# A change to a kernel

A Trainium2 kernel in raw Bass. Each change is traced through the code before it is run; then its result is given, and at the end why.

## The inputs

From the reference program:

~~~python
D_MODEL = 1024
BATCH = 1
SEQ = 128
DEPTH = 2
DEC_BATCH = 1
DEC_SEQ = 512
PAST_LEN = 128
GRID_W = 64
EPS = 1e-6
ROPE_BASE = 10000.0
Q_BLOCK = 128
N_BRANCH = 4
BRANCH_W = D_MODEL // 4
NA_HEADS = 4
NA_HEAD_DIM = 64
NA_KH = 8
NA_KW = 16
MLA_HEADS = 4
MLA_NOPE = 64
MLA_ROPE = 32
MLA_V = 64
MLA_Q_RANK = 384
MLA_KV_RANK = 256
DF_HEADS = 4
DF_HD = 32
DF_V = 64
SSM_HEADS = 4
SSM_P = 64
SSM_GROUPS = 2
SSM_N = 64
SSM_CONV = 3
SSM_CHUNK = 128
SSM_CONV_DIM = SSM_HEADS * SSM_P + 2 * SSM_GROUPS * SSM_N
N_EXPERTS = 16
EXPERT_FF = 1024
CAP_FACTOR = 2
IN_WIDTHS = (NA_HEADS * NA_HEAD_DIM, NA_HEADS * NA_HEAD_DIM, NA_HEADS * NA_HEAD_DIM,
             MLA_Q_RANK, MLA_KV_RANK, MLA_ROPE,
             DF_HEADS * 2 * DF_HD, DF_HEADS * 2 * DF_HD, DF_HEADS * DF_V,
             SSM_HEADS * SSM_P, SSM_HEADS * SSM_P, SSM_GROUPS * SSM_N, SSM_GROUPS * SSM_N, 2 * SSM_HEADS,
             N_BRANCH * D_MODEL)
IN_WIDTH = sum(IN_WIDTHS)
~~~

The reference program's inputs, by name, type and shape:

~~~text
x_prompt: float32 [1, 128, 1024]
x_sample: float32 [1, 512, 1024]
cache_na_k: float32 [1, 2, 128, 4, 64]
cache_na_v: float32 [1, 2, 128, 4, 64]
cache_mla_ckv: float32 [1, 2, 128, 256]
cache_mla_krope: float32 [1, 2, 128, 32]
cache_df_k: float32 [1, 2, 128, 4, 2, 32]
cache_df_v: float32 [1, 2, 128, 4, 64]
state_ssm: float32 [1, 2, 2, 4, 64, 64]
c: float32 [1, 1024]
c_ctx: float32 [1024]
mod_w: float32 [2, 1024, 6144]
mod_b: float32 [2, 6144]
norm1_g: float32 [2, 1024]
norm2_g: float32 [2, 1024]
w_in: float32 [2, 1024, 7080]
na_rel_bias: float32 [2, 4, 15, 31]
mla_q_norm_g: float32 [2, 384]
mla_kv_norm_g: float32 [2, 256]
mla_w_uq: float32 [2, 384, 384]
mla_w_ukv: float32 [2, 256, 512]
df_lambda: float32 [2, 4, 32]
df_subln_g: float32 [2, 64]
ssm_conv_w: float32 [2, 3, 512]
ssm_conv_b: float32 [2, 512]
ssm_dt_bias: float32 [2, 2, 4]
ssm_a_log: float32 [2, 2, 4]
ssm_d: float32 [2, 4]
ssm_norm_g: float32 [2, 256]
w_branch: float32 [2, 4, 256, 1024]
w_out: float32 [2, 1024, 1024]
router_w: float32 [2, 1024, 16]
exp_w_gate: float32 [2, 16, 1024, 1024]
exp_w_up: float32 [2, 16, 1024, 1024]
exp_w_down: float32 [2, 16, 1024, 1024]
final_norm_g: float32 [1024]
~~~

## The kernel

This version passes the check below. Parts that the changes do not touch are left out, as marked.

~~~python
import math
from contextlib import ExitStack, contextmanager
import numpy as np
import concourse.bass as bass
from concourse import mybir
F32 = mybir.dt.float32
F32R = mybir.dt.float32r
ALU = mybir.AluOpType
ACT = mybir.ActivationFunctionType
AXX = mybir.AxisListType.X
P = 128
D = 1024
KD = D // P
SAMPLE, PROMPT, CTX = 512, 128, 128
T = SAMPLE + PROMPT
NT = T // P
# ... lines 17 to 23 left out
NE = 16
FF = 1024
CAP_S, CAP_P = 2 * SAMPLE // NE, 2 * PROMPT // NE
SLOTS = CAP_S + CAP_P
# ... lines 28 to 35 left out
class Count:
    def __init__(self, sem):
        self.sem, self.n = sem, 0
# ... lines 39 to 42 left out
    def link(self, eng, ins):
        self.mark(ins)
        eng.wait_ge(self.sem, self.n)
class Load:
    def __init__(self, sem):
        self.sem, self.n = sem, 0
# ... lines 49 to 55 left out
def stage(nc, tag):
    with ExitStack() as own:
        sems = []
        def sem(name):
            s = own.enter_context(nc.semaphore(name + tag))
            sems.append(s.num)
            return s
        def sb(name, shape, dt=F32):
            return own.enter_context(nc.sbuf_tensor(name + tag, shape, dt))
# ... lines 65 to 69 left out
def layer_row(ap, layer):
    names = " ".join(f"d{i}" for i in range(len(ap.shape) - 1))
    first, rest = ("d0", names.split(" ", 1)[1] if " " in names else "")
# ... lines 73 to 75 left out
C_ID, C_LE, C_GE, C_ROT, C_BLK, C_ONE, C_SLOT, C_WIN = 0, 128, 256, 384, 512, 640, 768, 768 + SLOTS + 1
# ... lines 77 to 87 left out
K_NA, K_DF, K_CKV, K_KR, K_N = 0, 2, 4, 6, 7
# ... lines 89 to 92 left out
def build(nc, io):
    with ExitStack() as whole:
        def sb(name, shape, dt=F32):
            return whole.enter_context(nc.sbuf_tensor(name, shape, dt))
        g = {}
        g["ps"] = whole.enter_context(nc.psum_tensor("ps", [P, 8, 512], F32))
        g["cst"] = sb("cst", [P, C_END])
# ... lines 100 to 108 left out
        g["xe_loaded"] = [whole.enter_context(nc.semaphore(f"xe_loaded{i}")) for i in range(2)]
        g["rows_added"] = whole.enter_context(nc.semaphore("rows_added"))
        for name, slots in (("in_raw_loaded", 2), ("expert_raw_loaded", 4)):
            g[name] = [whole.enter_context(nc.semaphore(f"{name}{i}")) for i in range(slots)]
# ... lines 113 to 118 left out
        for layer in range(DEPTH):
# ... lines 120 to 148 left out
                tensor(moe, "rows", [SLOTS, NE], mybir.dt.uint32)
                tensor(moe, "weight", [SLOTS, NE])
                tensor(moe, "last_rows", [SLOTS, 1])
                tensor(moe, "pos", [P, NT, NE])
# ... lines 153 to 162 left out
IN_RAW, EXPERT_RAW = [P, 2, KD, 2 * P + 4], [P, 4, KD, 512]
# ... lines 164 to 172 left out
def load_expert(sp, io, g, layer, e, matrix, half, slot):
    src = io[("exp_w_gate", "exp_w_up", "exp_w_down")[matrix]][bass.ds(layer, 1)]
    src = src[:, e:e + 1] if isinstance(e, int) else src[:, bass.ds(e, 1)]
    columns = slice(half * 512, (half + 1) * 512)
    sp.dma_start(g["expert_raw"][:, slot], src.rearrange("l e (k p) n -> p (l e k) n", p=P)[:, :, columns]).then_inc(
        g["expert_raw_loaded"][slot], 16)
class Spread:
    def __init__(self, g, name, sem, tile):
        self.g, self.tile = g, tile
        self.sums_done, self.ms_ready, self.root_ready, self.rstd_ready, self.spread_done = (
            sem(name + k) for k in ("_sums_done", "_ms_ready", "_root_ready", "_rstd_ready", "_spread_done"))
    def sums(self, pe, k, square):
# ... lines 185 to 188 left out
        if k == KD - 1:
            last.then_inc(self.sums_done, 1)
# ... lines 191 to 194 left out
        act.activation(self.tile[:, 0:1], self.g["cst"][:, C_ONE:C_ONE + 1], table)
# ... lines 196 to 198 left out
    def mean(self, v):
        v.wait_ge(self.sums_done, 1)
        v.tensor_scalar(self.tile[:], self.g["ps"][:, 6, 0:QW], 32.0 * 32.0 / D, 32.0 * 32.0 * EPS, ALU.mult, ALU.add).then_inc(self.ms_ready, 1)
# ... lines 202 to 206 left out
        last = pe.matmul(spread_place(g)[:, q], g["cst"][32 * q:32 * q + 32, C_ONE:C_ONE + P], tile[32 * q:32 * q + 32], start=True, stop=True)
# ... lines 208 to 212 left out
def begin(nc, io, g):
    cond, silu, vec, x, h = g["cond"], g["silu"], g["vec"], g["x"], g["h"]
    with stage(nc, "") as (block, sem, sb):
        th = sb("cond_tanh", [P, KD, 2])
        th2 = sb("cond_tanh_gated", [P, KD, 2])
        raw = sb("begin_mod_raw", [P, MOD_A, KD, 512])
        part = Modulation(io, g, 0, "begin", sem, sb, 0, MOD_A, 512, [raw[:, i] for i in range(MOD_A)], 0, MOD_A)
        norm1 = Spread(g, "begin", sem, sb("begin_rms", [P, QW]))
        cond_loaded, vec_loaded, cst_loaded, x_loaded, rest = (
            sem("cond_loaded"), sem("begin_vec_loaded"), sem("cst_loaded"), sem("begin_x_loaded"), Load(sem("start_loads")))
        tanh_done, chain = sem("cond_tanh_done"), Count(sem("begin_vector_chain"))
        sq_ready, vsq_ready = sem("begin_sq_ready"), sem("begin_vector_sq_ready")
        @block.sync
        def _(sp):
            sp.dma_start(cond[:], io["cond"]).then_inc(cond_loaded, 16)
            sp.dma_start(g["cst"][:], io["cst"]).then_inc(cst_loaded, 16)
# ... lines 229 to 231 left out
            sp.dma_start(vec[:], layer_row(io["vec"], 0)).then_inc(vec_loaded, 16)
# ... lines 233 to 245 left out
        def _(pe):
# ... lines 247 to 251 left out
            pe.wait_ge(chain.sem, 3)
# ... lines 253 to 257 left out
        def _(v):
            chain.mark(v.memset(silu[:], 0.0))
            v.wait_ge(tanh_done, 1)
            chain.link(v, v.scalar_tensor_tensor(out=th2[:], in0=th[:], scalar=1.0, in1=cond[:], op0=ALU.add, op1=ALU.mult))
            chain.mark(v.tensor_scalar(silu[:, :, 0:2], th2[:], 0.5, None, ALU.mult))
# ... lines 263 to 267 left out
            for i in range(MOD_A):
                part.copy(v, i)
            v.wait_ge(vec_loaded, 16)
            part.add_bias(v)
            part.gain(v, g["gs1"][:], 8, V_N1)
class Modulation:
    def __init__(self, io, g, layer, name, sem, sb, first, n, width, slots, bank, banks, held=0):
# ... lines 275 to 281 stand in the diff
            sem(name + "_mod_" + k) for k in ("sums_done", "rows_done", "cols_done", "added"))
    def sums(self, i):
        return self.g["ps"][:, self.bank + i % self.banks, 0:P]
    def columns_place(self):
        return self.g["ps"][:, self.bank, 256:256 + 2 * self.blocks * self.n]
    def load(self, sp, i):
        n = len(self.slots)
        if i >= n:
            sp.wait_ge(self.sums_done, i - n + 1)
        src = self.io["mod_w"][bass.ds(self.layer, 1)] if not isinstance(self.layer, int) else self.io["mod_w"][self.layer:self.layer + 1]
# ... lines 292 to 309 stand in the diff
            v.wait_ge(self.cols_done, i - 1)
        v.tensor_copy(self.rows[:, i % 2, :], self.sums(i)).then_inc(self.rows_done, 1)
    def columns(self, pe, i):
        pe.wait_ge(self.rows_done, i + 1)
        picked = self.g["cst"][:, C_ID:C_ID + P].rearrange("p (q r) -> p q r", q=4)[:, :, 0:2]
        n = 2 * self.blocks
        out = self.columns_place()[:, n * i:n * i + n].rearrange("p (b r) -> p b r", r=2)
        for part in range(self.parts):
            last = pe.matmul(out, self.rows[:, i % 2, :], picked[:, part * self.blocks:(part + 1) * self.blocks, :],
                             start=(part == 0), stop=(part == self.parts - 1))
        last.then_inc(self.cols_done, 1)
    def add_bias(self, v):
        a, z = self.first, self.first + self.blocks * self.n
        v.wait_ge(self.cols_done, self.n)
        v.tensor_tensor(self.g["mod"][:, a:z, :], self.columns_place().rearrange("p (a b) -> p a b", b=2),
                        self.g["vec"][:, V_MODB + a:V_MODB + z].unsqueeze(2).broadcast_to([P, z - a, 2]), ALU.add).then_inc(self.added, 1)
# ... lines 326 to 330 left out
MOD_AHEAD, MOD_CHUNKS = 16, 48
MOD_A = MOD_AHEAD // 4
PART_W, EVERY, FIRST = 512, 3, 5
QW = T // 4
def projections(nc, io, g, layer):
    ps, h, x, gain, shift = g["ps"], g["h"], g["x"], g["gs1"], g["mod"][:, 0:KD, :]
    kt, qt, v_sb, sx, sz = g["kt"], g["qt"], g["v"], g["sx"], g["sz"]
    raw, raw_loaded = g["in_raw"], g["in_raw_loaded"]
    RAW, SPLIT, WV = 2, 2, IN_RAW[3]
# ... lines 340 to 355 left out
    with stage(nc, g["tag"]) as (block, sem, sb):
        whi = sb("in_w_hi", [P, SPLIT, KD, WV], F32R)
        wlo = sb("in_w_lo", [P, SPLIT, KD, WV], F32R)
        h_hi, h_lo = g["h_hi"], g["h_lo"]
        xn_ready, h_ready, h_prompt_ready, kept, rows_zeroed, rot_loaded = (
            sem("in_" + n) for n in ("xn_ready", "h_ready", "h_prompt_ready", "x_kept", "rows_zeroed", "rot_loaded"))
# ... lines 362 to 419 left out
        def copy_out(eng, odd, copy, done, split):
            for i in range(FEATURE_CHUNKS + NT):
                if i % 2 == odd:
                    eng.wait_ge(chunk_done, i + 1)
# ... lines 424 to 440 left out
        def _(v):
            def split_lo(i):
                v.wait_ge(w_hi_ready, i + 1)
                n = width(i)
                v.tensor_tensor(wlo[:, i % SPLIT, :, 0:n], raw[:, i % RAW, :, 0:n],
                                whi[:, i % SPLIT, :, 0:n].bitcast(F32), ALU.subtract).then_inc(w_lo_ready, 1)
            def normalise(k):
                v.tensor_tensor(quarters(h[:, k]), quarters(x[:, k]), spread_place(g), ALU.mult).then_inc(xn_ready, 1)
            def tokens_lo(k):
                v.wait_ge(h_hi_ready, k + 1)
                v.tensor_tensor(h_lo[:, k], h[:, k], h_hi[:, k].bitcast(F32), ALU.subtract).then_inc(h_lo_ready, 1)
# ... lines 452 to 461 left out
        def _(act):
            def split_hi(i):
# ... lines 464 to 467 left out
                act.activation(whi[:, i % SPLIT, :, 0:n], raw[:, i % RAW, :, 0:n], ACT.Copy).then_inc(w_hi_ready, 1)
            split_hi(0)
            for k in range(KD):
                act.wait_ge(xn_ready, k + 1)
                act.activation(h[:, k, 0:SAMPLE], h[:, k, 0:SAMPLE], ACT.Identity,
                               bias=shift[:, k, 0:1], scale=gain[:, k, 0:1]).then_inc(h_ready, 1)
                act.wait_ge(h_ready, k + 1)
                act.wait_ge(h_prompt_ready, k + 1)
# ... lines 476 to 479 left out
        def _(pool):
            for k in range(KD):
                pool.wait_ge(xn_ready, k + 1)
                pool.tensor_scalar(h[:, k, SAMPLE:T], h[:, k, SAMPLE:T], gain[:, k, 1:2], shift[:, k, 1:2],
                                   ALU.mult, ALU.add).then_inc(h_prompt_ready, 1)
# ... lines 485 to 487 left out
def latent_heads(nc, io, g, layer):
    ps, cst, vec, kt, qt, cq = g["ps"], g["cst"], g["vec"], g["kt"], g["qt"], g["cq"]
    qn, qr, kn, mv = g["qn"], g["qr"], g["kn"], g["mv"]
    SPLIT = ((0, SAMPLE, 0), (SAMPLE, T, OWN_P))
    def pair(b, n=T):
        return ps[:, b:b + 2].rearrange("p a b -> p (a b)")[:, 0:n]
    with stage(nc, g["tag"]) as (block, sem, sb):
# ... lines 495 to 501 left out
        sq_ready, sums_done, ms_ready, root_ready, rstd_ready, spread_done, out_done = (
# ... lines 503 to 625 left out
class Gates:
    KH = KD // 2
    HALF = T // 2
    def __init__(self, io, g, layer, name, sem, sb, first, bank, th):
        self.io, self.layer, self.first, self.th = io, layer, first, th
        self.h_hi, self.h_lo, self.out = g["h_hi"], g["h_lo"], g["ps"][:, bank, 0:self.HALF]
        self.raw = sb(name + "_gate_raw", [P, 2, self.KH, P])
        self.whi = sb(name + "_gate_w_hi", [P, 3, self.KH, P], F32R)
        self.wlo = sb(name + "_gate_w_lo", [P, 3, self.KH, P], F32R)
# ... lines 635 to 638 left out
    def load(self, sp, m):
        if m >= 2:
            sp.wait_ge(self.w_lo_ready, m - 1)
        w = layer_row(self.io["w_in"], self.layer)[:, O_GATE:IN_W].rearrange("(k p) n -> p k n", p=P)
        c, kh = self.first + m // 2, m % 2
        sp.dma_start(self.raw[:, m % 2], w[:, kh * self.KH:(kh + 1) * self.KH, c * P:(c + 1) * P]).then_inc(self.raw_loaded[m % 2], 16)
# ... lines 645 to 659 left out
    def split_lo(self, v, m):
        v.wait_ge(self.w_hi_ready, m + 1)
        v.tensor_tensor(self.wlo[:, m % 3], self.raw[:, m % 2], self.whi[:, m % 3].bitcast(F32), ALU.subtract).then_inc(self.w_lo_ready, 1)
    def half(self, pe, j):
# ... lines 664 to 667 left out
        for kh in range(2):
# ... lines 669 to 671 left out
            for k in range(self.KH):
                kk = kh * self.KH + k
# ... lines 674 to 686 left out
def attention(nc, io, g, layer):
    ps, cst, vec, kt, qt, br = g["ps"], g["cst"], g["vec"], g["kt"], g["qt"], g["br"]
# ... lines 689 to 691 left out
    def add(branch, hd, t, comp, pair):
        lo, c = 64 * (hd % 2), hd // 2
        if branch == NA:
            parts = [(qt[lo:lo + 64, c, :], kt[lo:lo + 64, K_NA + c, :])]
        elif branch == MLA:
            parts = [(qn[lo:lo + 64, c, :], kn[lo:lo + 64, c, :]),
                     (qr[32 * hd:32 * hd + 32, :], kt[32 * hd:32 * hd + 32, K_KR, :])]
        else:
            d0 = lo + 32 * comp
            parts = [(qt[d0:d0 + 32, 2 + c, :], kt[d0:d0 + 32, K_DF + c, :])]
# ... lines 702 to 738 left out
    with stage(nc, g["tag"]) as (block, sem, sb):
# ... lines 740 to 758 left out
        chain = Count(sem("attention_vector_chain"))
# ... lines 760 to 859 left out
        def _(v):
# ... lines 861 to 902 left out
            def copy_out(p):
                rows = out_rows(p)
# ... lines 905 to 923 left out
def ssm(nc, io, g, layer):
    ps, cst, vec, sx, sz, br = g["ps"], g["cst"], g["vec"], g["sx"], g["sz"], g["br"]
# ... lines 926 to 928 left out
    with stage(nc, g["tag"]) as (block, sem, sb):
# ... lines 930 to 956 left out
        chain = Count(sem("ssm_vector_chain"))
# ... lines 958 to 971 left out
        EARLY = 3
        def gate_slots(s):
            first = EARLY + 2 * s
# ... lines 975 to 1128 left out
        def _(v):
            link = lambda ins: chain.link(v, ins)
# ... lines 1131 to 1133 left out
            for c in range(4):
# ... lines 1135 to 1144 left out
                ins = v.scalar_tensor_tensor(out=xc[:, c], in0=sx[:, c, 2:2 + CW], scalar=w[2], in1=xc[:, c], op0=ALU.mult, op1=ALU.add)
# ... lines 1146 to 1211 left out
            def update(s):
# ... lines 1213 to 1219 left out
                for gr in range(2):
                    lo = 64 * gr
                    for m in range(2):
                        hd = 2 * gr + m
                        st = state[lo:lo + 64, t // 4, dr, m, :]
                        ins = v.scalar_tensor_tensor(out=st, in0=st, scalar=e0[lo:lo + 64, s % 3, hd, lc:lc + 1],
# ... lines 1226 to 1252 left out
def merge(nc, io, g, layer):
    ps, x, h, mod = g["ps"], g["x"], g["h"], g["mod"]
    cst = g["cst"]
    BIAS_AT = 4
    RAW, SPLIT, PER, THS, PAIRS = 4, 4, 2, 4, 3
# ... lines 1258 to 1267 left out
    with stage(nc, g["tag"]) as (block, sem, sb):
        raw = g["merge_raw"][:].rearrange("p a b c -> p (a b c)").rearrange("p (s k c) -> p s k c", s=RAW, k=KD)
# ... lines 1270 to 1275 left out
        whi = sb("merge_w_hi", [P, SPLIT, KD, P], F32R)
        wlo = sb("merge_w_lo", [P, SPLIT, KD, P], F32R)
# ... lines 1278 to 1282 left out
        part = Modulation(io, g, layer, "merge", sem, sb, MOD_AHEAD, (MOD_CHUNKS - MOD_AHEAD) * P // PART_W, PART_W,
                          [part_raw[:, i] for i in range(2)], 6, 2)
        after = {EVERY * i + FIRST: i for i in range(part.n)}
# ... lines 1286 to 1295 left out
        chain = Count(sem("merge_vector_chain"))
        def rows(c):
# ... lines 1298 to 1303 left out
        def _(sp):
            def load_raw(i):
# ... lines 1306 to 1308 left out
                if i * PER < NC:
                    n, c = divmod(i * W, D)
                    src = layer_row(io["w_branch"], layer).rearrange("n (k p) d -> n p k d", p=P)[n]
                    sp.dma_start(raw[:, i % RAW, 0:2], src[:, :, c:c + W]).then_inc(raw_loaded[i % RAW], 16)
                else:
                    c = i * W - NC * P
                    src = layer_row(io["w_out"], layer).rearrange("(k p) n -> p k n", p=P)
                    sp.dma_start(raw[:, i % RAW], src[:, :, c:c + W]).then_inc(raw_loaded[i % RAW], 16)
# ... lines 1317 to 1340 left out
            sp.dma_start(rw[:, :, 0:NE], layer_row(io["router_w"], layer).rearrange("(k p) n -> p k n", p=P)).then_inc(rw_loaded, 16)
            if layer + 1 < DEPTH:
                src = io["mod_w"][bass.ds(layer + 1, 1)].rearrange("l (k p) n -> p (l k) n", p=P)
                for i in range(2):
                    sp.wait_ge(part.sums_done, part.n - 1 + i)
# ... lines 1346 to 1457 left out
        def _(v):
            def split_lo(c):
                v.wait_ge(w_hi_ready, c + 1)
                (lo, src), (hi, _) = chunk_weights(wlo, c), chunk_weights(whi, c)
                v.tensor_tensor(lo, src, hi.bitcast(F32), ALU.subtract).then_inc(w_lo_ready, 1)
            def mix_split_lo(d):
                v.wait_ge(mix_hi_ready, d + 1)
                v.tensor_tensor(bm_lo[:, mix_slot(d)], mix[:, d], bm_hi[:, mix_slot(d)].bitcast(F32), ALU.subtract).then_inc(mix_lo_ready, 1)
            def branch_lo(k):
                v.wait_ge(br_hi_ready, k + 1)
                v.tensor_tensor(bm_lo[:, k], h[:, k], bm_hi[:, k].bitcast(F32), ALU.subtract).then_inc(br_lo_ready, 1)
# ... lines 1469 to 1499 left out
            for d in range(KD):
# ... lines 1501 to 1505 left out
                if d + SPLIT < KD:
                    split_lo(NC + d + SPLIT)
# ... lines 1508 to 1511 left out
            chain.link(v, v.tensor_copy(bias[:], ps[:, 4, 480:482]))
            v.tensor_tensor(bias[:, 1:2], bias[:, 1:2], bias[:, 0:1], ALU.subtract)
            norm2.mean(v)
            norm2.reciprocal(v)
def route(nc, io, g, layer):
    ps, cst, x, h, mod, pos, info, rms = (g[n] for n in ("ps", "cst", "x", "h", "mod", "pos", "tok_info", "rms2"))
    gain, shift, bias = g["gs2"], mod[:, 24:32, :], g["router_shift"]
# ... lines 1519 to 1524 stand in the diff
        return (0, tok) if tok < SAMPLE else (32, tok - SAMPLE)
    with stage(nc, g["tag"]) as (block, sem, sb):
        htok = sb("htok", [P, NT, D])
        logit = sb("logits", [P, QW])
        spread = sb("rms_spread", [P, 4, QW])
        aff = sb("aff", [P, NT, NE])
        mx, su, rc = (sb("aff_" + n, [P, NT]) for n in ("max", "sum", "rec"))
        e = sb("aff_exp", [P, NT, NE])
        left, chosen, slot = (sb(n, [48, SAMPLE]) for n in ("aff_left", "chosen", "slot"))
        top, off = sb("aff_top", [48, 8]), sb("slot_offset", [48, 1])
        (spread_done, spread_ready, logit_ready, logit_turned, arg_ready, exp_done, aff_ready, aff_turned, slot_ready, slot_turned,
         left_init, info_ids, info_hi, xn_ready, h_ready, h_prompt_ready, tok_turned, tok_copied, rows_out, vec_loaded, raw_read) = (
            sem("route_" + n) for n in (
                "spread_done", "spread_ready", "logit_ready", "logit_turned", "arg_ready", "exp_done", "aff_ready", "aff_turned", "slot_ready",
                "slot_turned", "left_init", "info_ids", "info_hi", "xn_ready", "h_ready", "h_prompt_ready", "tok_turned", "tok_copied",
                "rows_out", "vec_loaded", "raw_read"))
        chain = Count(sem("route_vector_chain"))
        more = layer + 1 < DEPTH
        if more:
            part = Modulation(io, g, layer + 1, "n2", sem, sb, 0, MOD_A, 512,
                              [g[n][:, i] for n in ("mod_raw", "merge_raw") for i in range(2)], 0, 2, held=MOD_A)
        @block.sync
        def _(sp):
            for u in range(2):
                load_expert(sp, io, g, layer, 0, u // 2, u % 2, u)
# ... lines 1550 to 1562 stand in the diff
            pool.memset(left[:], -0.5).then_inc(left_init, 1)
            pool.wait_ge(left_init, 2)
            pool.memset(off[32:48], float(CAP_S)).then_inc(left_init, 1)
            pool.tensor_scalar(left[32:48, P:P + 48], cst[32:48, C_SLOT + 2:C_SLOT + 50], 0.0, None, ALU.add).then_inc(left_init, 1)
            pool.wait_ge(left_init, 4)
            pool.wait_ge(spread_ready, 1)
            for k in range(KD):
                pool.tensor_tensor(quarters(h[:, k]), quarters(x[:, k]), spread[:], ALU.mult).then_inc(xn_ready, 1)
            ids = cst[:, C_TOK:C_TOK + NT].unsqueeze(2).broadcast_to([P, NT, NE])
            pool.tensor_copy(info[:, :, :, 0], ids)
            pool.tensor_copy(info[:, :, :, 3], ids)
            pool.wait_ge(aff_ready, 1)
            pool.tensor_copy(info[:, :, :, 1], aff[:]).then_inc(info_hi, 1)
            pool.wait_ge(info_hi, 1)
            pool.tensor_tensor(info[:, :, :, 2], aff[:], info[:, :, :, 1].bitcast(F32), ALU.subtract)
        @block.tensor
        def _(pe):
            def turn(out, a, identity):
                return pe.matmul(out, a, identity, start=True, stop=True)
            pe.wait_ge(raw_read, 1)
            spread_rows(pe, g, rms).then_inc(spread_done, 1)
            pe.wait_ge(logit_ready, 1)
            pe.transpose(ps[:, 3, LOGIT:LOGIT + P], logit[:, 0:P], cst[:, C_ID:C_ID + P])
# ... lines 1586 to 1591 stand in the diff
            for q in range(3):
                turn_part(0, QW * q, q, 0, P)
            turn_part(0, 3 * QW, 3, 0, 32)
            turn_part(32, 0, 3, 32, 96)
            for q, r in BLOCKS:
# ... lines 1597 to 1599 left out
            for k in range(KD):
                pe.wait_ge(h_ready, k + 1)
                pe.wait_ge(h_prompt_ready, k + 1)
                if k == 0:
                    pe.wait_ge(spread_ready, 1)
                elif k >= 2:
                    pe.wait_ge(tok_copied, k - 1)
                for t in range(NT):
# ... lines 1608 to 1621 stand in the diff
                return turn(ps[r:r + n, 3, SLOT + NE * tile:SLOT + NE * tile + NE], slot[:, c:c + n], cst[0:48, C_ID + row:C_ID + row + NE])
            for q in range(3):
                turn_slots(0, P, q, QW * q)
            for q, r in BLOCKS:
# ... lines 1626 to 1631 stand in the diff
            act.activation(spread[:], spread_place(g), ACT.Copy).then_inc(spread_ready, 1)
            act.wait_ge(arg_ready, 1)
            act.activation(e[:], e[:], ACT.Exp).then_inc(exp_done, 1)
            def apply(k):
                act.wait_ge(xn_ready, k + 1)
                act.activation(h[:, k, 0:SAMPLE], h[:, k, 0:SAMPLE], ACT.Identity,
                               bias=shift[:, k, 0:1], scale=gain[:, k, 0:1]).then_inc(h_ready, 1)
                act.activation(h[:, k, SAMPLE:T], h[:, k, SAMPLE:T], ACT.Identity,
                               bias=shift[:, k, 1:2], scale=gain[:, k, 1:2]).then_inc(h_prompt_ready, 1)
            def copy_rows(i):
                act.wait_ge(part.sums_done, i + 1)
                if i >= 2:
                    act.wait_ge(part.cols_done, i - 1)
                act.activation(part.rows[:, i % 2, :], part.sums(i), ACT.Copy).then_inc(part.rows_done, 1)
            apply(0)
            for k in range(KD):
                if k + 1 < KD:
                    apply(k + 1)
                act.wait_ge(tok_turned, k + 1)
                b = turn_banks(k)
# ... lines 1652 to 1662 stand in the diff
            v.tensor_tensor(logit[:], ps[:, 7, 0:QW], rms[:], ALU.mult).then_inc(raw_read, 1)
            v.wait_ge(raw_read, 1)
            link(v.tensor_scalar(logit[:], logit[:], bias[:, 0:1], None, ALU.add))
            v.tensor_scalar(logit[HEAD:P, 32:QW], logit[HEAD:P, 32:QW], bias[HEAD:P, 1:2], None, ALU.add).then_inc(logit_ready, 1)
            v.wait_ge(logit_turned, 1)
            logits = ps[:, 3, LOGIT:LOGIT + QW].rearrange("p (t e) -> p t e", t=NT)[:, :, 0:NE]
            link(v.tensor_reduce(mx[:], logits, AXX, ALU.max))
            v.tensor_tensor(e[:], logits, mx[:].unsqueeze(2).broadcast_to([P, NT, NE]), ALU.subtract).then_inc(arg_ready, 1)
            v.wait_ge(exp_done, 1)
            link(v.tensor_reduce(su[:], e[:], AXX, ALU.add))
            link(v.reciprocal(rc[:], su[:]))
            v.tensor_tensor(aff[:], e[:], rc[:].unsqueeze(2).broadcast_to([P, NT, NE]), ALU.mult).then_inc(aff_ready, 1)
            v.wait_ge(left_init, 4)
            v.wait_ge(aff_turned, 1)
            chain.mark(v.tensor_copy(left[0:NE], ps[0:NE, 2, 0:SAMPLE]))
            link(v.tensor_copy(left[32:48, 0:PROMPT], ps[32:48, 2, 0:PROMPT]))
            for _r in range(CAP_S // 8):
                link(v.max(out=top[:], in_=left[:]))
                link(v.match_replace(out=left[:], in_to_replace=top[:], in_values=left[:], imm_value=-1.0))
# ... lines 1682 to 1699 stand in the diff
        return ps[0:rows_, b:b + 2].rearrange("p a b -> p (a b)")[:, 0:n]
    def turned(b):
        return ps[:, b:b + 2, 0:4 * SLOTS]
    def part(j, u):
        return UNITS * j + LEAD + u
    def halves(e, u):
        return e * (2 * UNITS) + 2 * (LEAD + u)
    with stage(nc, g["tag"]) as (block, sem, sb):
        whi = sb("w_hi", [P, SPLIT, KH, 512], F32R)
        wlo = sb("w_lo", [P, SPLIT, KH, 512], F32R)
        xhi = sb("xe_hi", [P, 2, KD, SLOTS], F32R)
        xlo = sb("xe_lo", [P, 2, KD, SLOTS], F32R)
        hhi = sb("hid_hi", [P, KD, SLOTS], F32R)
        hlo = sb("hid_lo", [P, KD, SLOTS], F32R)
        place = g["h"][0:SLOTS].rearrange("p a b -> p (a b)")
        xe = place[:, 0:2 * D].rearrange("p (a b) -> p a b", a=2)
        ye = place[:, 2 * D:4 * D].rearrange("p (a b) -> p a b", a=2)
        hid = place[:, 4 * D:4 * D + FF]
        xe_loaded, rows_added = g["xe_loaded"], g["rows_added"]
        x, mod = g["x"], g["mod"]
# ... lines 1720 to 1737 stand in the diff
        yhi, ylo = (w[0:SLOTS, 0].rearrange("p a b -> p (a b)")[:, 0:D] for w in (whi, wlo))
        behind = raw[:, 2:4].rearrange("p a b c -> p (a b c)")[:, KD * T:KD * T + QW + 1]
        after = Spread(g, "exp", sem, behind[:, 0:QW])
        sum_loaded = [sem(f"sum_loaded{t}") for t in range(NT)]
        (tok_turned, tok_added, token_row_loaded, onehot_ready, yhi_ready, ylo_ready, added_done, x_added, sq_ready) = (
            sem("exp_" + n) for n in ("tok_turned", "tok_added", "token_row_loaded", "onehot_ready", "yhi_ready", "ylo_ready", "last_added_done",
# ... lines 1744 to 1746 left out
        (split_free, hi_ready, lo_ready, xe_turned, xhi_ready, xlo_ready, gate_tanh, gated, hid_ready,
         hid_turned, hhi_ready, hlo_ready, ye_free, ye_ready) = (
            sem("exp_" + n) for n in (
                "split_free", "hi_ready", "lo_ready", "xe_turned", "xhi_ready", "xlo_ready", "gate_tanh", "gated",
                "hid_ready", "hid_turned", "hhi_ready", "hlo_ready", "ye_free", "ye_ready"))
        def each_pair(eng, body):
            with eng.Fori(0, NE // 2 - 1) as q:
# ... lines 1754 to 1758 left out
        def _(sp):
            def load(e, matrix, half, slot):
                load_expert(sp, io, g, layer, e, matrix, half, slot)
            def expert(e, q, j, before_last, last_one):
                if last_one:
                    return
                for u in range(UNITS):
                    sp.wait_ge(lo_ready, halves(e, u + 1))
                    slot = part(j, u) % RAW
                    if u < NEXT0:
                        load(e, DOWN, u, slot)
                    elif u < DOWN0:
                        load(e + 1, UP, u - NEXT0, slot)
                    elif before_last:
# ... lines 1773 to 1778 stand in the diff
            each_pair(sp, expert)
            sp.wait_ge(rows_added, layer * ADDED + 16 * (NE - 2))
            sp.dma_start(token_row, io["token_row"]).then_inc(token_row_loaded, 16)
            sp.wait_ge(lo_ready, halves(NE - 1, NEXT0))
            sp.wait_ge(rows_added, layer * ADDED + ADDED)
# ... lines 1784 to 1789 left out
        def _(pool):
            def gather(e):
                pool.indirect_dma_start(out=xe[:, e % 2, :], out_offset=None, in_=io["tok_rows"],
                                        in_offset=bass.IndirectOffsetOnAxis(rows[:, e:e + 1], 0)).then_inc(xe_loaded[e % 2], 16)
            pool.sem_inc(ye_free, 2)
# ... lines 1795 to 1803 stand in the diff
                    pool.wait_ge(xe_turned, e + 1)
                    gather(e + 2)
                if e == NE - 1:
                    break
                pool.wait_ge(ye_ready, e + 2)
                pool.indirect_dma_start(out=io["sum_rows"], out_offset=bass.IndirectOffsetOnAxis(rows[:, e:e + 1], 0),
                                        in_=ye[:, e % 2, :], in_offset=None, compute_op=ALU.add).then_inc(rows_added, 16)
                pool.wait_ge(rows_added, layer * ADDED + 16 * (e + 1))
                pool.sem_inc(ye_free, 1)
        @block.tensor
        def _(pe):
            def turn_tokens(q, j):
                pe.wait_ge(xe_loaded[j], layer * (8 * NE) + (q * 16 + 16))
                for k in range(KD):
                    last = pe.transpose(ps[:, 4 + k // 4, (k % 4) * SLOTS:(k % 4 + 1) * SLOTS], xe[:, j, k * P:(k + 1) * P],
                                        cst[0:SLOTS, C_ID:C_ID + SLOTS])
                last.then_inc(xe_turned, 1)
            def unit(e, j, u, bank, hi, lo, first=0, end=2):
                for kh in range(first, end):
                    s = (2 * part(j, u) + kh) % SPLIT
                    pe.wait_ge(lo_ready, halves(e, u) + (kh + 1))
                    for k in range(KH * kh, KH * kh + KH):
                        w = k % KH
                        pe.matmul(ps[0:SLOTS, bank, :], hi[:, k, :], whi[:, s, w, :], start=(k == 0), stop=False)
                        pe.matmul(ps[0:SLOTS, bank, :], hi[:, k, :], wlo[:, s, w, :], start=False, stop=False)
                        last = pe.matmul(ps[0:SLOTS, bank, :], lo[:, k, :], whi[:, s, w, :], start=False, stop=(k == KD - 1))
                    last.then_inc(split_free, 1)
# ... lines 1831 to 1837 left out
            def expert(e, q, j, before_last, last_one):
# ... lines 1839 to 1842 left out
                else:
                    pe.wait_ge(xlo_ready, e + 2)
# ... lines 1845 to 1871 left out
            def turn_sums(t):
# ... lines 1873 to 1878 left out
                last.then_inc(tok_turned, 1)
            def add_last(k):
# ... lines 1881 to 1889 left out
                d = slice(k * P, (k + 1) * P)
# ... lines 1891 to 1894 left out
            def square_sums(k):
                pe.wait_ge(sq_ready, k + 1)
                if k == 0:
                    pe.wait_ge(ylo_ready, 1)
                after.sums(pe, k, square[:, k])
# ... lines 1900 to 1916 stand in the diff
            each_pair(pe, expert)
        @block.scalar
        def _(act):
            def split_hi(e, q, j, u):
                i = part(j, u)
                act.wait_ge(raw_loaded[i % RAW], layer * (16 * NE * UNITS // RAW) + (q * (16 * 2 * UNITS // RAW) + 16 * (i // RAW + 1)))
                for kh in range(2):
                    act.wait_ge(split_free, halves(e, u) + (kh + 1))
                    act.activation(whi[:, (2 * i + kh) % SPLIT], raw[:, i % RAW, KH * kh:KH * kh + KH], ACT.Copy).then_inc(hi_ready, 1)
            def tokens_hi(nth, j):
                act.wait_ge(xe_turned, nth)
                act.activation(xhi[:, j].rearrange("p (a b) c -> p a (b c)", a=2), turned(4), ACT.Copy).then_inc(xhi_ready, 1)
            def gate(multiplied):
                act.wait_ge(split_free, multiplied + SPLIT)
                act.activation(hid, pair(0, SLOTS, FF), ACT.Tanh, scale=0.5).then_inc(gate_tanh, 1)
            def expert(e, q, j, before_last, last_one):
# ... lines 1933 to 1937 left out
                act.activation(hhi[:].rearrange("p (a b) c -> p a (b c)", a=2), turned(6), ACT.Copy).then_inc(hhi_ready, 1)
# ... lines 1939 to 1946 left out
                if last_one:
                    for i in range(2):
                        act.wait_ge(split_free, halves(e, NEXT0 + i + 1) + SPLIT)
                        act.activation(yhi[:, i * 512:(i + 1) * 512], ps[0:SLOTS, 6 + i, :], ACT.Copy, scale=weight[:, e:e + 1]).then_inc(yhi_ready, 1)
# ... lines 1951 to 1962 left out
            act.sem_inc(ye_ready, 1)
# ... lines 1964 to 1970 left out
            act.wait_ge(slots_done, 1)
            each_pair(act, expert)
        @block.vector
        def _(v):
            def split_lo(e, j, u, first=0, end=2):
                i = part(j, u)
                for kh in range(first, end):
                    s = (2 * i + kh) % SPLIT
                    v.wait_ge(hi_ready, halves(e, u) + (kh + 1))
                    v.tensor_tensor(wlo[:, s], raw[:, i % RAW, KH * kh:KH * kh + KH], whi[:, s].bitcast(F32),
                                    ALU.subtract).then_inc(lo_ready, 1)
            def tokens_lo(nth, j):
                v.wait_ge(xhi_ready, nth)
                v.tensor_tensor(xlo[:, j].rearrange("p (a b) c -> p a (b c)", a=2), turned(4),
                                xhi[:, j].bitcast(F32).rearrange("p (a b) c -> p a (b c)", a=2), ALU.subtract).then_inc(xlo_ready, 1)
            def gate(nth):
                v.wait_ge(gate_tanh, nth)
                v.scalar_tensor_tensor(out=hid, in0=hid, scalar=1.0, in1=pair(0, SLOTS, FF), op0=ALU.add, op1=ALU.mult).then_inc(gated, 1)
            def add_sums(t):
                grp = int(t == NT - 1)
                v.wait_ge(tok_turned, t + 1)
# ... lines 1992 to 1996 left out
            def last_lo(e, i):
                v.wait_ge(yhi_ready, i + 1)
                d = slice(i * 512, (i + 1) * 512)
                v.scalar_tensor_tensor(out=ylo[:, d], in0=ps[0:SLOTS, 6 + i, :], scalar=weight[:, e:e + 1], in1=yhi[:, d].bitcast(F32),
                                       op0=ALU.mult, op1=ALU.subtract).then_inc(ylo_ready, 1)
            def expert(e, q, j, before_last, last_one):
# ... lines 2003 to 2012 left out
                v.tensor_tensor(hlo[:].rearrange("p (a b) c -> p a (b c)", a=2), turned(6),
                                hhi[:].bitcast(F32).rearrange("p (a b) c -> p a (b c)", a=2), ALU.subtract).then_inc(hlo_ready, 1)
                if last_one:
# ... lines 2016 to 2023 left out
                    for k in range(KD):
                        v.wait_ge(added_done, k + 1)
                        for a, z, o in GROUP_COLUMNS:
                            ins = v.scalar_tensor_tensor(out=x[:, k, a:z], in0=ps[:, sum_banks(NT + k) + o, 0:z - a],
# ... lines 2028 to 2031 left out
                else:
                    split_lo(e, j, DOWN0 + 1)
                    gate(e + 2)
                    split_lo(e, j, UNITS)
                    split_lo(e, j, UNITS + 1)
                    if before_last:
                        split_lo(e, j, UNITS + 2)
                        split_lo(e, j, UNITS + 3)
                    else:
                        tokens_lo(e + 3, j)
            for e in range(2):
                pick(v, e).then_inc(pick_ready, 1)
# ... lines 2044 to 2063 stand in the diff
            tokens_lo(2, 1)
            each_pair(v, expert)
def finish(nc, io, g):
    x, h, gain = g["x"], g["h"], g["fin"]
    with stage(nc, "") as (block, sem, sb):
# ... lines 2069 to 2105 left out
def lay_out(a):
# ... lines 2107 to 2128 left out
    part = lambda first, n: w[:, :, first:first + n]
# ... lines 2130 to 2137 left out
    rows = []
# ... lines 2139 to 2171 left out
    io = {n: nc.dram_tensor(f"in_{n}", a.shape, mybir.dt.from_np(a.dtype), kind="ExternalInput").ap() for n, a in arrays.items()}
    for n, shape in OUTS.items():
        io[n] = nc.dram_tensor(f"out_{n}", shape, F32, kind="ExternalOutput").ap()
    for n in ("tok_rows", "sum_rows"):
        io[n] = nc.dram_tensor(n, (T, D), F32).ap()
# ... lines 2177 to 2181 left out
~~~

## The check

Each version is built for the chip and then run in the instruction-level simulator with its race detector on. The run must end, and the outputs must be finite and agree with the reference within bounds. A version can fail by a data race, a semaphore race, a deadlock, NaN or inf, wrong values, a read of memory that it has not written, or a refusal by the build. The simulator fills memory that was never written with NaN and refuses most reads of bytes that still belong to an earlier tile. The race detector takes semaphore waits and drains, with what follows from them, as order. Queue order serves between TensorE's matmuls and transposes, except in the row-tile case below; on another engine it does not order a compute instruction's write after an earlier compute instruction's read, whatever the distance. It also counts as data races, when nothing orders them, two engines on one PSUM bank and 32-partition quadrant, reads included; two matmuls from different row tiles of one tiling mode into one bank and quadrant; and two Pool instructions in which different Q7 cores both read or both write the same 16 partitions, the cores being counted from each operand's start partition. A wait on an engine's compute instruction covers its earlier compute instructions. Most reads of SBUF or PSUM bytes last written under another tensor's name are refused, padding included.

## Change 1, to the kernel above

~~~diff
--- before.py
+++ after.py
@@ -275,7 +275,7 @@
         self.io, self.g, self.layer, self.first, self.n, self.width = io, g, layer, first, n, width
         self.bank, self.banks, self.blocks = bank, banks, width // P
         self.parts, self.held = 4 // self.blocks, held
-        self.slots = slots
+        self.slots, self.rows_of = slots, KD // self.parts
         self.rows = sb(name + "_mod_rows", [P, 2, P])
         self.raw_loaded = [sem(f"{name}_mod_raw_loaded{i}") for i in range(len(slots))]
         self.sums_done, self.rows_done, self.cols_done, self.added = (
@@ -292,18 +292,20 @@
         c = self.first * P + i * self.width
         sp.dma_start(self.slots[i % n], src.rearrange("l (k p) n -> p (l k) n", p=P)[:, :, c:c + self.width]).then_inc(
             self.raw_loaded[i % n], 16)
-    def products(self, pe, i):
+    def products(self, pe, i, first=0, end=None):
         n, rows = len(self.slots), KD // self.parts
+        end = rows if end is None else end
         if i >= self.held:
             pe.wait_ge(self.raw_loaded[i % n], 16 * (i // n + 1))
         if i >= self.banks:
             pe.wait_ge(self.rows_done, i - self.banks + 1)
-        for kk in range(rows):
+        for kk in range(first, end):
             for q in range(4):
                 k, b = q // self.blocks * rows + kk, q % self.blocks
                 last = pe.matmul(self.sums(i)[32 * q:32 * q + 32], self.g["silu"][:, k, :],
                                  self.slots[i % n][:, k, b * P:(b + 1) * P], start=(kk == 0), stop=(kk == rows - 1))
-        last.then_inc(self.sums_done, 1)
+        if end == rows:
+            last.then_inc(self.sums_done, 1)
     def copy(self, v, i):
         v.wait_ge(self.sums_done, i + 1)
         if i >= 2:
@@ -1519,6 +1521,7 @@
     LOGIT, SLOT = 0, 160
     BLOCKS = [(b, 32 * b) for b in range(4)]
     HEAD = 96
+    STORES = ((0, 4), (4, 6), (6, 8))
     def turn_banks(k):
         return 4 + 2 * (k % 2)
     def row_of(tok):
@@ -1550,13 +1553,13 @@
             if more:
                 sp.dma_start(g["vec"][:], layer_row(io["vec"], layer + 1)).then_inc(vec_loaded, 16)
             rows = io["tok_rows"].rearrange("(t p) d -> p t d", p=P)
-            for half in range(2):
-                sp.wait_ge(tok_copied, KD // 2 * (half + 1))
-                d = slice(half * (D // 2), (half + 1) * (D // 2))
+            for a, z in STORES:
+                sp.wait_ge(tok_copied, z)
+                d = slice(a * P, z * P)
                 sp.dma_start(rows[:, :, d], htok[:, :, d]).then_inc(rows_out, 16)
-            for u in range(2, EXPERT_RAW[1]):
-                load_expert(sp, io, g, layer, 0, u // 2, u % 2, u)
-            sp.wait_ge(rows_out, 32)
+                if a == 0:
+                    load_expert(sp, io, g, layer, 0, 1, 0, 2)
+            sp.wait_ge(rows_out, 16 * len(STORES))
         @block.gpsimd
         def _(pool):
             pool.memset(off[:], 0.0).then_inc(left_init, 1)
@@ -1586,6 +1589,8 @@
             for q, r in BLOCKS:
                 last = turn(ps[r:r + 32, 3, LOGIT + P:LOGIT + P + 32], logit[r:r + 32, P:QW], cst[r:r + 32, C_ID + r:C_ID + r + 32])
             last.then_inc(logit_turned, 1)
+            if more:
+                part.products(pe, 0)
             pe.wait_ge(aff_ready, 1)
             def turn_part(row, c, tile, r, n):
                 return turn(ps[row:row + NE, 2, c:c + n], aff[:, tile, :], cst[:, C_ID + r:C_ID + r + n])
@@ -1608,14 +1613,11 @@
                     b = turn_banks(k) + t // 4
                     last = pe.transpose(ps[:, b, (t % 4) * P:(t % 4 + 1) * P], h[:, k, t * P:(t + 1) * P], cst[:, C_ID:C_ID + P])
                 last.then_inc(tok_turned, 1)
-                if more and k in (1, 2):
-                    part.products(pe, k - 1)
-                if more and k in (5, 6):
-                    part.columns(pe, k - 5)
-                    part.products(pe, k - 3)
-            if more:
-                part.columns(pe, 2)
-                part.columns(pe, 3)
+                if more and k in (2, 4, 6):
+                    part.columns(pe, k // 2 - 1)
+                if more and k < 6:
+                    i, half = divmod(k + 2, 2)
+                    part.products(pe, i, part.rows_of // 2 * half, part.rows_of // 2 * (half + 1))
             pe.wait_ge(slot_ready, 1)
             def turn_slots(r, n, tile, tok):
                 row, c = row_of(tok)
@@ -1626,6 +1628,8 @@
                 turn_slots(r, 32, 3, 3 * QW + r)
                 last = turn_slots(r, 32, 4, QW * q + P)
             last.then_inc(slot_turned, 1)
+            if more:
+                part.columns(pe, MOD_A - 1)
         @block.scalar
         def _(act):
             act.wait_ge(spread_done, 1)
@@ -1652,11 +1656,8 @@
                 act.activation(htok[:, :, k * P:(k + 1) * P],
                                ps[:, b:b + 2].rearrange("p a b -> p (a b)")[:, 0:T].rearrange("p (t d) -> p t d", t=NT),
                                ACT.Copy).then_inc(tok_copied, 1)
-                if more and k in (3, 4):
-                    copy_rows(k - 3)
-            if more:
-                copy_rows(2)
-                copy_rows(3)
+                if more and k in (0, 2, 4, 6):
+                    copy_rows(k // 2)
         @block.vector
         def _(v):
             link = lambda ins: chain.link(v, ins)
@@ -1682,18 +1683,18 @@
             link(v.tensor_scalar(chosen[:], left[:], -0.75, None, ALU.is_lt))
             link(v.tensor_tensor_scan(slot[:], cst[0:48, C_ONE:C_ONE + 1].broadcast_to([48, SAMPLE]), chosen[:], 0.0, ALU.mult, ALU.add))
             v.scalar_tensor_tensor(out=slot[:], in0=slot[:], scalar=off[:, 0:1], in1=chosen[:], op0=ALU.add, op1=ALU.mult).then_inc(slot_ready, 1)
+            v.wait_ge(slot_turned, 1)
+            v.tensor_copy(pos[:], ps[:, 3, SLOT:SLOT + NT * NE].rearrange("p (a b) -> p a b", a=NT))
             if more:
                 v.wait_ge(vec_loaded, 16)
                 part.add_bias(v)
                 part.gain(v, g["gs1"][:], 8, V_N1)
-            v.wait_ge(slot_turned, 1)
-            v.tensor_copy(pos[:], ps[:, 3, SLOT:SLOT + NT * NE].rearrange("p (a b) -> p a b", a=NT))
 def experts(nc, io, g, layer):
     ps, cst, rows, weight = (g[n] for n in ("ps", "cst", "rows", "weight"))
     RAW, SPLIT, KH = EXPERT_RAW[1], 4, KD // 2
     GATE, UP, DOWN = range(3)
     UNITS, LEAD = EXPERT_UNITS, 2
-    PICKS, TURN_AT = 10, 10
+    FIRST_PICKS = 8
     UP0, NEXT0, DOWN0 = 0, 2, 4
     raw, raw_loaded = g["expert_raw"], g["expert_raw_loaded"]
     def pair(b, rows_, n):
@@ -1720,18 +1721,22 @@
         tok = raw[:, 0:2].rearrange("p a b c -> p (a b c)")[:, 0:NT * D].rearrange("p (t d) -> p t d", t=NT)
         square = raw[:, 2:4].rearrange("p a b c -> p (a b c)")[:, 0:KD * T].rearrange("p (k t) -> p k t", k=KD)
         pos, info = g["pos"], g["tok_info"]
-        picks = wlo[:, 2:4].rearrange("p a b c -> p (a b c)")[:, 0:PICKS * NT * SLOTS].rearrange("p (n t s) -> p n t s", n=PICKS, t=NT)
+        first_picks = wlo[:, 2:4].rearrange("p a b c -> p (a b c)")[:, 0:FIRST_PICKS * NT * SLOTS].rearrange("p (n t s) -> p n t s", n=FIRST_PICKS, t=NT)
+        later_picks = [a.rearrange("p k s -> p (k s)")[:, 0:NT * SLOTS].rearrange("p (t s) -> p t s", t=NT)
+                       for a in (xhi[:, 1], xlo[:, 1], hhi[:], hlo[:])]
+        def pick_place(e):
+            return first_picks[:, e] if e < FIRST_PICKS else later_picks[(e - FIRST_PICKS) % len(later_picks)]
         found = {"first": ps[0:SLOTS, 6, 0:4], "second": ps[0:SLOTS, 7, 0:4],
                  "others": ps[0:SLOTS, 3, 0:4 * NE].rearrange("p (e i) -> p e i", i=4)}
         early = (found["first"], found["second"])
         def found_of(e):
             return early[e] if e < 2 else found["others"][:, e]
-        pick_ready, picked, rows_ready, slots_done, first_lo_ready = (
-            sem("choose_" + n) for n in ("pick_ready", "picked", "rows_ready", "slots_done", "first_lo_ready"))
+        pick_ready, picked, rows_ready, slots_done = (
+            sem("choose_" + n) for n in ("pick_ready", "picked", "rows_ready", "slots_done"))
         def pick(eng, e):
-            if e >= PICKS:
-                eng.wait_ge(picked, e - PICKS + 1)
-            return eng.tensor_tensor(picks[:, e % PICKS], cst[:, C_SLOT + 1:C_SLOT + 1 + SLOTS].unsqueeze(1).broadcast_to([P, NT, SLOTS]),
+            if e >= FIRST_PICKS + len(later_picks):
+                eng.wait_ge(picked, e - len(later_picks) + 1)
+            return eng.tensor_tensor(pick_place(e), cst[:, C_SLOT + 1:C_SLOT + 1 + SLOTS].unsqueeze(1).broadcast_to([P, NT, SLOTS]),
                                      pos[:, :, e:e + 1].broadcast_to([P, NT, SLOTS]), ALU.is_equal)
         token_row = ye[:, 1, 0:T]
         onehot = xhi[0:SLOTS, 0].rearrange("p a b -> p (a b)")
@@ -1773,6 +1778,8 @@
                         load(e + 1, DOWN, u - DOWN0, slot)
                     else:
                         load(e + 2, GATE, u - DOWN0, slot)
+            sp.wait_ge(xe_loaded[0], layer * (8 * NE) + 16)
+            load(0, UP, 1, 3)
             for u in range(LEAD):
                 sp.wait_ge(lo_ready, 2 * (u + 1))
                 load(1, GATE, u, u)
@@ -1795,9 +1802,6 @@
             for e in range(2):
                 pool.wait_ge(rows_ready, e + 1)
                 gather(e)
-                if e == 0:
-                    pool.wait_ge(hi_ready, 1)
-                    pool.tensor_tensor(wlo[:, 0], raw[:, 0, 0:KH], whi[:, 0].bitcast(F32), ALU.subtract).then_inc(first_lo_ready, 1)
             pool.wait_ge(slots_done, 1)
             for e in range(NE):
                 if e + 2 < NE:
@@ -1900,17 +1904,17 @@
             def find(e):
                 pe.wait_ge(pick_ready, e + 1)
                 for t in range(NT):
-                    last = pe.matmul(found_of(e), picks[:, e % PICKS, t, :], info[:, t, e, :], start=(t == 0), stop=(t == NT - 1))
+                    last = pe.matmul(found_of(e), pick_place(e)[:, t, :], info[:, t, e, :], start=(t == 0), stop=(t == NT - 1))
                 last.then_inc(picked, 1)
             pe.sem_inc(split_free, SPLIT)
-            for e in range(TURN_AT):
+            for e in range(FIRST_PICKS):
                 find(e)
             turn_tokens(0, 0)
-            for e in range(TURN_AT, NE):
+            pe.wait_ge(xlo_ready, 1)
+            unit(0, 0, -LEAD, 0, xhi[:, 0], xlo[:, 0])
+            for e in range(FIRST_PICKS, NE):
                 find(e)
-            pe.wait_ge(xlo_ready, 1)
-            pe.wait_ge(first_lo_ready, 1)
-            for i in range(LEAD):
+            for i in range(1, LEAD):
                 unit(0, 0, i - LEAD, i, xhi[:, 0], xlo[:, 0])
             turn_tokens(0, 1)
             pe.wait_ge(slots_done, 1)
@@ -2044,20 +2048,21 @@
             for e in range(2):
                 v.wait_ge(picked, e + 1)
                 v.tensor_copy(rows[:, e:e + 1], early[e][:, 0:1]).then_inc(rows_ready, 1)
-            for e in range(2, NE):
-                if e == NE - 2:
-                    tokens_lo(1, 0)
+            for e in range(2, FIRST_PICKS):
                 pick(v, e).then_inc(pick_ready, 1)
-            v.wait_ge(first_lo_ready, 1)
-            v.sem_inc(lo_ready, 1)
+            split_lo(0, 0, -2, 0, 1)
+            tokens_lo(1, 0)
             split_lo(0, 0, -2, 1, 2)
+            for e in range(FIRST_PICKS, NE):
+                pick(v, e).then_inc(pick_ready, 1)
+            v.wait_ge(picked, FIRST_PICKS)
+            split_lo(0, 0, -1)
             v.wait_ge(picked, NE)
             for e in range(2):
                 v.tensor_reduce(weight[:, e:e + 1], early[e][:, 1:3], AXX, ALU.add)
             v.tensor_copy(rows[:, 2:NE], found["others"][:, 2:NE, 0])
             v.tensor_copy(g["last_rows"][:], found["others"][:, NE - 1, 0:1])
             v.tensor_reduce(weight[:, 2:NE], found["others"][:, 2:NE, 1:3], AXX, ALU.add).then_inc(slots_done, 1)
-            split_lo(0, 0, -1)
             split_lo(0, 0, UP0)
             split_lo(0, 0, UP0 + 1)
             gate(1)
~~~

### Trace

1. The diff in order.
- `Modulation.rows_of` is new; `products` takes `first`/`end` and increments `sums_done` only when `end == rows`.
- `STORES` splits the `htok` stores into three, with `rows_out` to 48. Expert raw slot 2 is loaded after the first store, and slot 3 leaves `route`.
- PE in `route`: `products(0)` moves before `aff_ready`. `columns(0..2)` come at k=2, 4, 6, half products at k=0..5, and `columns(3)` after `slot_turned`. PSUM banks 0 and 1.
- ACT: `copy_rows(0..3)` after k=0, 2, 4, 6.
- DVE: the `pos` copy precedes `add_bias`.
- `experts`: eight picks in `wlo[:, 2:4]`, later ones in `xhi[:,1]`, `xlo[:,1]`, `hhi`, `hlo`. `first_lo_ready` and the Pool subtraction are gone. SP loads slot 3 after `xe_loaded[0]`. PE and DVE orders change.

2. Split products. Width 512 gives `blocks` 4, `parts` 1, rows 8, `rows_of` 8. `divmod(k + 2, 2)` gives (1,0), (1,1), (2,0), (2,1), (3,0), (3,1) for k=0..5, with ranges 0:4 and 4:8. `start` falls at kk=0 and `stop` at kk=7. `sums_done` reaches 1 before the loop, 2 at k=1, 3 at k=3, 4 at k=5. The counts agree with the waits.

3. Can a `columns` matmul clear the bits of an open `products` group in bank 0? Columns use bank 0, columns 256 up. Group 2 is open from k=2 (after `columns(0)`) to k=3, and no columns matmul lies between. `columns(1)` follows at k=4, once group 2 is closed. Group 3 is in bank 1. No partial sum is lost.

4. Stores: `tok_copied` 4, 6, 8 match columns 0:512, 512:768, 768:1024, and the last wait is 48 for three DMAs. `htok` columns are stored only after their copies.

5. Banks 0 and 1 between PE and ACT, with real steps.
- k=0: ACT runs `copy_rows(0)`, reading `ps[:, 0, 0:128]`. PE writes bank 1 (product 1) and banks 4 to 7. No clash.
- k=2: PE `columns(0)` waits `rows_done` 1, so ACT's read of bank 0 is over. Then product 2 writes bank 0. ACT `copy_rows(1)` reads bank 1.
- k=4: PE issues the transposes, and the last increments `tok_turned` to 5. Then `columns(1)` waits `rows_done` 2, already met by `copy_rows(1)`, and writes `ps[:, 0, 264:272]`, bank 0, all partitions.
- ACT at k=4: waits `tok_turned` 5, copies to `htok`, then `copy_rows(2)` waits `sums_done` 3 and `cols_done` `i - 1` = 1, and reads `ps[:, 0, 0:128]`, bank 0, all partitions.

6. Does any wait put `columns(1)` before ACT's read? `tok_turned` 5 is incremented by a transpose ahead of `columns(1)` on the PE queue. `sums_done` 3 comes from k=3. `cols_done` 1 is `columns(0)`; `columns(1)` makes it 2. None covers `columns(1)`. In the other direction, `columns(1)` needs only `rows_done` 2, while `copy_rows(2)` makes it 3. So the PE write and the ACT read of bank 0 are unordered, in all four quadrants. The Trainium skill's PSUM page says any two different engines on one bank and quadrant collide, disjoint columns included.

7. Did the former order close this? There `columns(1)` stood at k=6 and `copy_rows(2)` came after the k=7 copy, whose `tok_turned` 8 lies behind `columns(1)`. That order is gone. Does something on ACT delay it further? `apply(5)` waits only `xn_ready` 6 from Pool. Nothing there depends on `columns(1)`.

8. Neighbouring cases. `copy_rows(3)` reads bank 1 at k=6 beside `columns(2)` in bank 0: different banks, clean. Product 3 waits `rows_done` 2 before writing bank 1. `columns(2)` waits `rows_done` 3, after the bank 0 read. `columns(3)` waits 4. The `rows` buffer: `copy_rows(2)` overwrites `rows[:, 0]` after `cols_done` 1, which is right; `copy_rows(3)` needs 2. DVE `add_bias` waits `cols_done` 4.

9. `products(0)` moved early: it writes bank 0 while DVE reads bank 3 logits and bank 7 is already read. `spread_place` is not printed; the k=0 wait on `spread_ready` before banks 4 and 5 suggests those banks, but its lines are left out. The held slots have no load wait in either order; the completing wait is in lines left out.

10. Experts, space for picks: `wlo[:, 2:4]` has 4096 elements and eight picks take 8*400 = 3200. Each later place has 8*80 = 640 against 400. All are F32R, as before.

11. Deadlock between picks and finds? DVE issues picks 2..7, `split_lo` half 0, `tokens_lo(1, 0)`, half 1, picks 8..11, then pick 12 waits `picked` 9. PE finds 0..7, turns tokens, waits `xlo_ready` 1 and `lo_ready` 1 and 2, then `find(8)`. Each need is met by an earlier item on the other side. Pick 15 waits `picked` 12.

12. Reuse of pick bytes: `split_lo(0, 0, -1)` writes `wlo` slots 2 and 3 after `picked` 8, when all eight first picks are read. `tokens_hi(2, 1)` writes `xhi[:, 1]` after `xe_turned` 2, which PE issues after the last find. `hhi` and `hlo` are written only in the expert bodies, after the hidden turn on PE.

13. Slot 3's load waits `xe_loaded[0]` at 16 per layer base; the gather of expert 2 waits `xe_turned` 1, so it cannot supply that count. Removing `first_lo_ready` leaves `lo_ready` incremented by DVE alone, first by half 0: 1, 2, then 3, 4. That count holds.

14. Weighing. The experts changes hold on the printed lines. The one fault is in `route` at layer 0, where `more` is true: `columns(1)` on PE and `copy_rows(2)` on ACT share bank 0 with no order between them. The detector goes by waits, so it should report this whatever the timing. The forecast is a data race on a PSUM bank.

Verdict before the run: it fails with a data race (chance of passing: 4 in 100).

### Result

The version failed with a data race.

~~~text
PsumBankConflict: PSUM bank conflict (core 0): Activation READ(ps) and the earlier PE WRITE(ps) both use PSUM bank 0, partitions 0-31, and nothing orders them: the earlier instruction is PE instruction #5102 and engine Activation is only synchronized with PE instructions through #5101.
Prior Instruction I-9582 :  PE Matmult wait:S[n2_mod_rows_done0]>=2 out=[dt.float32@ps_set+264:[[4096, 128], [1, 8]]] in=[dt.float32@cst_set:[[920, 128], [32, 4], [1, 2]], dt.float32@n2_mod_rows0_set+128:[[256, 128], [1, 128]]] start_tensor_calc=True stop_tensor_calc=True tile_size=(128, 128) tile_position=(0, 0)  update:S[n2_mod_cols_done0]++1
Current Instruction I-9697 : ACT Activation wait:S[n2_mod_cols_done0]>=1 out=[dt.float32@n2_mod_rows0_set:[[256, 128], [1, 128]]] in=[dt.float32@ps_set:[[4096, 128], [1, 128]], 0, 1, 0] func=ActivationFunctionType.Copy  update:S[n2_mod_rows_done0]++1
~~~

## Trying a fix

Steps 5 to 7 found it: PE #5102 is `columns(1)`, waiting `n2_mod_rows_done` 2 and writing `ps_set+264`; the Activation read at `ps_set` is `copy_rows(2)`, whose wait `n2_mod_cols_done>=1` covers only `columns(0)`. That wait has to cover `columns(1)` too, so 2.

~~~diff
--- before.py
+++ after.py
@@ -1646,5 +1646,5 @@
                 act.wait_ge(part.sums_done, i + 1)
                 if i >= 2:
-                    act.wait_ge(part.cols_done, i - 1)
+                    act.wait_ge(part.cols_done, 2)
                 act.activation(part.rows[:, i % 2, :], part.sums(i), ACT.Copy).then_inc(part.rows_done, 1)
             apply(0)
~~~

`copy_rows(2)` now follows `columns(1)`, and `columns(2)` already waits for `rows_done` 3. `columns(1)` needs only `rows_done` 2 and the k=4 transposes, so no cycle of waits arises. `copy_rows(3)` already waited for 2, and it reads bank 1. No space is added. The remaining risk is a second fault in the reordered start of `experts`, whose Activation prologue is left out; the printed counts hold, so a pass is likely. Chance of passing: 83 in 100.

The patched version passed the check.

The run confirms that waiting for `cols_done` 2 orders `copy_rows(2)` behind `columns(1)`, and that no second fault shows in the check; the patched version was not run on a chip. The patch cures the fault. It gives up only the overlap of `columns(1)` with the third row copy, since `copy_rows(3)` keeps its old count. The rearranged stores, products and picks all stay, and no other printed place needs mending.

## Why change 1 failed

The deciding rule, from the Trainium skill's PSUM page, is that two engines may not share a bank and quadrant at once, disjoint columns included.

A chip is exposed too: the page describes an error notification and wrong data for colliding readers. Whether these two overlap in time on a chip was not measured.

In the kernel before the change, `columns(1)` stood at k=6, and ACT copied the third row only after its k=7 wait on `tok_turned`, an increment behind that write on the PE queue.

The trace in hindsight. The forecast was right. Steps 5 and 6 decided it and hold, and step 7 correctly named the old protection.

Step 9 rested on left-out lines for `spread_place` and for the held slots' load wait, and step 12 on the left-out expert bodies for `hhi` and `hlo`. The pass of the patched version, which keeps those parts, settles these for the check only. No second fault was named, and none showed.

To carry over. When matmuls and copy-outs are interleaved more tightly, check every access by one engine against every access by another engine to the same PSUM bank and quadrant, disjoint columns included, and find the wait that orders the two, in either direction. A semaphore wait gives that order only if its count covers the earlier access or an instruction that follows it in order.
